# A change to a kernel

A Trainium2 kernel in Tile for eight cores. Each change is traced through the code before it is run; then its result is given, and at the end why.

## The inputs

From the reference program:

~~~python
D_MODEL = 1024
BATCH = 1
SEQ = 1024
DEPTH = 1
GRID_W = 64
CTX_LEN = 256
D_MIX = D_MODEL
D_CONV = D_MIX // 2
CONV_HEADS = 8
CONV_HEAD_DIM = D_CONV // CONV_HEADS
D_CONV_H = (CONV_HEADS // 2) * CONV_HEAD_DIM
D_SSM = D_MIX - D_CONV
SSM_GROUP = 16
SSM_GROUPS = D_SSM // SSM_GROUP
SSM_STATE = 64
D_IN = 3 * D_CONV + D_SSM
D_FF = 2816
N_MOD = 9
EPS = 1e-6
DT_MIN = 1e-3
DT_MAX = 1e-1
kernel_name = "hymba_style_conv_s5_macaron_dit_block"
_drawn_inputs = setup_float32
def setup_float32(seed: int = 0) -> dict:
    key = jax.random.key(0)
    ks = iter(jax.random.split(key, 40))
    f32 = jnp.float32
    def nrm(shape, scale):
        return scale * jax.random.normal(next(ks), shape, f32)
    def gain(shape):
        return 1.0 + nrm(shape, 0.05)
    L = DEPTH
    G, P, H = SSM_GROUPS, SSM_STATE, SSM_GROUP
    return {
        'x': nrm((BATCH, SEQ, D_MODEL), 1.0),
        'c': nrm((BATCH, D_MODEL), 1.0),
        'ctx': nrm((BATCH, CTX_LEN, D_MODEL), 1.0),
        'c_ctx': nrm((D_MODEL,), 1.0),
        'w_ada': nrm((L, D_MODEL, N_MOD * D_MODEL), 0.5 * D_MODEL ** -0.5),
        'b_ada': nrm((L, N_MOD * D_MODEL), 0.02),
        'ffn1_g_pre': gain((L, D_MODEL)),
        'ffn1_g_post': gain((L, D_MODEL)),
        'ffn1_w_gu': nrm((L, D_MODEL, 2 * D_FF), D_MODEL ** -0.5),
        'ffn1_w_down': nrm((L, D_FF, D_MODEL), D_FF ** -0.5),
        'mix_g_pre': gain((L, D_MODEL)),
        'mix_g_post': gain((L, D_MODEL)),
        'w_in': nrm((L, D_MODEL, D_IN), D_MODEL ** -0.5),
        'conv_w': nrm((L, 3, D_CONV), 3 ** -0.5),
        'ssm_lam_re': -0.5 + nrm((L, 2, G, P), 0.01),
        'ssm_lam_im': math.pi * jnp.arange(P, dtype=f32) + nrm((L, 2, G, P), 0.01),
        'ssm_log_dt': jax.random.uniform(next(ks), (L, 2, G), f32, math.log(DT_MIN), math.log(DT_MAX)),
        'ssm_b_re': nrm((L, 2, G, P, H), H ** -0.5),
        'ssm_b_im': nrm((L, 2, G, P, H), H ** -0.5),
        'ssm_c_re': nrm((L, 2, G, H, P), 0.5),
        'ssm_c_im': nrm((L, 2, G, H, P), 0.5),
        'ssm_d': nrm((L, D_SSM), 0.5),
        'w_glu': nrm((L, D_SSM, D_SSM), D_SSM ** -0.5),
        'b_glu': nrm((L, D_SSM), 0.02),
        'w_out': nrm((L, D_MIX, D_MODEL), D_MIX ** -0.5),
        'ffn2_g_pre': gain((L, D_MODEL)),
        'ffn2_g_post': gain((L, D_MODEL)),
        'ffn2_w_gu': nrm((L, D_MODEL, 2 * D_FF), D_MODEL ** -0.5),
        'ffn2_w_down': nrm((L, D_FF, D_MODEL), D_FF ** -0.5),
    }
def setup_float32(seed=0):
    import zlib
    import numpy as np
    out = dict(_drawn_inputs(seed))
    spreads = {}
    factors = {'ctx': 173.64,
     'c_ctx': 41.032,
     'ffn1_g_pre': 4.784,
     'ffn1_g_post': 6.721,
     'mix_g_post': 3.53,
     'ssm_lam_re': 200.0,
     'b_glu': 55.137,
     'ffn2_g_pre': 5.712,
     'ffn2_g_post': 7.574,
     'w_glu': 2.683,
     'ssm_lam_im': 3.648,
     'ssm_log_dt': 4.189,
     'ssm_b_re': 4.015,
     'ssm_b_im': 3.853,
     'ssm_c_re': 4.018,
     'ssm_c_im': 4.025}
    for name, (base, spread) in spreads.items():
        noise = np.random.default_rng([zlib.crc32(name.encode()), seed]).standard_normal(out[name].shape)
        drawn = base * np.exp(spread * noise) if base else spread * noise
        out[name] = jnp.asarray(drawn.astype(out[name].dtype))
    for name, factor in factors.items():
        out[name] = (out[name] * factor).astype(out[name].dtype)
    return out
def setup_inputs():
    return {k: jnp.asarray(v).astype(jnp.bfloat16) for k, v in setup_float32(0).items()}
~~~

## The kernel

This version passes the check below. Parts that the changes do not touch are left out, as marked.

~~~python
import math
import concourse.bass as bass
from concourse import mybir
from concourse.libnrt import CoreAddress, get_dma_mask_from_physical, logical_to_physical_core_id
from concourse.replica_groups import get_hbm_peer
BF = mybir.dt.bfloat16
F32 = mybir.dt.float32
I32 = mybir.dt.int32
AF = mybir.ActivationFunctionType
ALU = mybir.AluOpType
POOL = mybir.EngineType.Pool
P = 128
GROUPS = [list(range(8))]
EPS = 1e-6
MAGIC = 12582912.0
TWO_PI = 2.0 * math.pi
SIN_SCALE = TWO_PI * (1.0 - 3e-7)
NX, NC = 128, 32
NT = NX + NC
FG = [(0, 2), (2, 5), (5, 8), (8, 11)]
def input_shard_spec():
    c8 = ("core_a", "core_b", "hbm")
# ... lines 23 to 37 left out
class Kernel:
    def __init__(self, tc, ins, outs, pool, psum):
        self.tc, self.nc, self.ins, self.out = tc, tc.nc, ins, outs[0]
        self.pool, self.psum = pool, psum
        self.flip = 0
    def sb(self, shape, dtype, name, tag=None, bufs=1):
        if tag is None:
            return self.pool.tile(shape, dtype, name=name)
        return self.pool.tile(shape, dtype, name=name, tag=tag, bufs=bufs)
    def ps(self, shape, dtype, tag):
        return self.psum.tile(shape, dtype, name="ps_" + tag, tag=tag)
    def exchange(self, out, src, kind, pattern):
        with self.tc.collective(replica_groups=GROUPS, shared_outs=[out], sems=1) as cc:
            inc = cc.remote_dma_broadcast_einops(out, src, remote_sem=cc.sems[0], **{kind: pattern})
            cc.wait_inc(cc.sems[0], inc, acquire=[out])
    def to_peer(self, pairs, stream):
        tc = self.tc
        with tc.collective(replica_groups=GROUPS, shared_outs=[o for o, _ in pairs], sems=len(pairs), stream=stream) as cc:
            for arm in tc.SwitchCoreId([POOL], n=128):
                peer = get_hbm_peer(arm.pa)
                for (o, src), sem in zip(pairs, cc.sems):
                    cc.remote_dma(o, src, remote_sem=sem, pid=peer.peer_pid, routing_id=peer.peer_routing_id, dma_engine_mask=peer.peer_dma_mask)
            for (o, _), sem in zip(pairs, cc.sems):
                cc.wait_inc(sem, 16, acquire=[o])
    def rsqrt(self, v, shape, name, out=None):
        nc = self.nc
        y = self.sb(shape, F32, name + "_y")[:]
        t = self.sb(shape, F32, name + "_t")[:]
        nc.vector.tensor_scalar(out=y.bitcast(I32), in0=v.bitcast(I32), scalar1=1, scalar2=None, op0=ALU.arith_shift_right)
        nc.vector.tensor_scalar(out=y.bitcast(I32), in0=y.bitcast(I32), scalar1=-1.0, scalar2=float(0x5F3759DF), op0=ALU.mult, op1=ALU.add)
        for _ in range(2):
            nc.vector.scalar_tensor_tensor(out=t, in0=y, scalar=-0.5, in1=y, op0=ALU.mult, op1=ALU.mult)
            nc.vector.tensor_tensor(out=t, in0=t, in1=v, op=ALU.mult)
            nc.vector.scalar_tensor_tensor(out=y, in0=t, scalar=1.5, in1=y, op0=ALU.add, op1=ALU.mult)
        return y
    def evac(self, out, in_):
        self.flip ^= 1
        if self.flip:
            self.nc.scalar.copy(out=out, in_=in_)
        else:
            self.nc.vector.tensor_copy(out=out, in_=in_)
    def rms_scale(self, out, sums):
        t = self.sb([P, NT], F32, "rms", "rms", 2)[:, 0 : out.shape[-1]]
        self.nc.scalar.activation(out=t, in_=sums, func=AF.Sqrt, scale=1.0 / 1024.0, bias=self.eps[:])
        with self.nc.allow_low_precision(reason="the scale multiplies bf16 activations"):
            self.nc.vector.reciprocal(out=out, in_=t)
    def preload(self, func, after):
        t = self.sb([1, 1], F32, "preload", "preload", 2)
        self.nc.scalar.activation(out=t[:], in_=after, func=func, scale=0.0, bias=self.eps[0:1, :])
    def hold(self, tile_elem, after, engine=None):
        if after is not None:
            (engine or self.nc.gpsimd).tensor_copy(out=tile_elem, in_=after)
    def load_gu(self, name, h, i, after=None, engine=None):
        src = self.ins[name][0].rearrange("(k p) c -> p k c", p=P)
        a, b = FG[i]
        w = self.sb([P, 8, 2, 128 * (b - a)], BF, name + str(i), "gu%d" % i)
        self.hold(w[0:1, 0, 0, 0:1], after, engine)
        for j in range(2):
            self.nc.sync.dma_start(out=w[:, :, j, :], in_=src[:, :, bass.ds(h * 1408 + (j * 2816 + a * 128), 128 * (b - a))])
        return w
    def load_down(self, name, after=None):
        src = self.ins[name][0].rearrange("(f p) c -> p f c", p=P)
        tiles = []
        for i, (a, b) in enumerate(((0, 6), (6, 11))):
            w = self.sb([P, b - a, 1024], BF, name + str(i), "wd%d" % i)
            if i == 0:
                self.hold(w[0:1, 0, 0:1], after)
            self.nc.sync.dma_start(out=w[:], in_=src[:, a:b, :])
            tiles.append(w)
        return tiles
    def gate_up(self, rhs, n, wgu, then=None):
        nc = self.nc
        act = self.sb([P, 11, 2 * NT], BF, "ffn_act", "ffn_act")
        def mm(p, i, f, gu, k, j):
            cs = slice((f - FG[i][0]) * 128, (f - FG[i][0]) * 128 + 128)
            nc.tensor.matmul(p[:], lhsT=wgu[i][:, k, gu, cs], rhs=rhs(k, j), start=k == 0, stop=k == 7)
        def finish(pg, pu, f, cols):
            m = cols.stop - cols.start
            sg = self.sb([P, 2 * NT], BF, "ffn_sg", "ffn_sg", 2)
            nc.scalar.activation(out=sg[:, 0:m], in_=pg[:], func=AF.Silu)
            nc.vector.tensor_tensor(out=act[:, f, cols], in0=sg[:, 0:m], in1=pu[:], op=ALU.mult)
        work = [(0, None, 0)] + [(0, f, 1) for f in range(*FG[0])] + [(i, f, None) for i in (1, 2, 3) for f in range(*FG[i])]
        for step, (i, f, j) in enumerate(work):
            if f is None:
                fs = range(*FG[0])
# ... lines 123 to 138 left out
        self.preload(AF.Sqrt, act[0:1, 10, 0:1])
        return act
    def down_t(self, act, cols, wd, j):
        py = self.ps([P, 2, cols.stop - cols.start], F32, "y")
        for i in range(2):
            d = 2 * j + i
            for f in range(11):
                w = wd[0][:, f] if f < 6 else wd[1][:, f - 6]
                self.nc.tensor.matmul(py[:, i, :], lhsT=w[:, d * 128 : (d + 1) * 128], rhs=act[:, f, cols], start=f == 0, stop=f == 10)
        return py
    def down(self, act, cols, wd, half, plus=None):
        py = self.ps([P, 512], F32, "y")
        for f in range(11):
            w = wd[0][:, f] if f < 6 else wd[1][:, f - 6]
            self.nc.tensor.matmul(py[:], lhsT=act[:, f, cols], rhs=w[:, half * 512 : half * 512 + 512], start=f == 0, stop=f == 10 and not plus)
        if plus:
            self.nc.tensor.matmul(py[:], lhsT=plus[0][:], rhs=plus[1], start=False, stop=True)
        return py
    def add_normed(self, y, gp, x, name):
        nc, sb = self.nc, self.sb
        V = nc.vector
        ss = sb([P, 4], F32, name + "_ss")
        r = sb([P, 2], F32, name + "_r")
        z = sb([P, 2, 512], BF, name + "_z", "r_z")
        o = sb([P, 2, 512], BF, name + "_o", name + "_o")
        ys = [y(0), y(1)]
        for i in range(2):
            sqj = sb([P, 512], BF, name + "_sq", "A", 4)
            nc.scalar.activation(out=sqj[:], in_=ys[1 - i], func=AF.Square, accum_out=ss[:, 1 - i : 2 - i])
            V.tensor_tensor(out=z[:, i], in0=ys[i], in1=gp[:, 512 * i : 512 * i + 512], op=ALU.mult)
        V.tensor_tensor(out=ss[:, 0:1], in0=ss[:, 0:1], in1=ss[:, 1:2], op=ALU.add)
        self.rms_scale(r[:, 0:1], ss[:, 0:1])
        for i in range(2):
            V.scalar_tensor_tensor(out=o[:, i], in0=z[:, i], scalar=r[:, 0:1], in1=x[:, 512 * i : 512 * i + 512], op0=ALU.mult, op1=ALU.add)
            sqj = sb([P, 512], BF, name + "_sq", "A", 4)
            nc.scalar.activation(out=sqj[:], in_=o[:, i], func=AF.Square, accum_out=ss[:, 2 + i : 3 + i])
        V.tensor_tensor(out=ss[:, 2:3], in0=ss[:, 2:3], in1=ss[:, 3:4], op=ALU.add)
        self.rms_scale(r[:, 1:2], ss[:, 2:3])
        return o, r[:, 1:2]
    def spread(self, col, name, tag):
        bc = self.sb([P, 8, P], BF, name, tag)
        self.nc.gpsimd.tensor_copy(out=bc[:], in_=col.unsqueeze(2).to_broadcast([P, 8, P]))
        return bc
    def row_of(self, bc, ident, name):
        nc = self.nc
        o = self.sb([P, 1024], BF, name)
        for half in range(2):
            ps = self.ps([P, 4, P], F32, "u")
            for k in range(4):
                nc.tensor.matmul(ps[:, k, :], lhsT=bc[:, 4 * half + k, :], rhs=ident, start=True, stop=True)
            nc.scalar.copy(out=o[:, 512 * half : 512 * half + 512], in_=ps[:].rearrange("p k d -> p (k d)"))
        return o
    def keep_warm(self, rhs, n):
        p = self.ps([P, rhs.shape[-1]], F32, "g")
        for i in range(n):
            self.nc.tensor.matmul(p[:], lhsT=self.ones[:], rhs=rhs, start=True, stop=True)
    def build(self):
        tc, nc, ins, sb = self.tc, self.nc, self.ins, self.sb
        V = nc.vector
        pid = nc.sync.partition_id()
        hf = pid & 1
        gpid = nc.gpsimd.partition_id()
        ident = sb([P, P], BF, "ident")
        nc.gpsimd.memset(ident[:], 0.0)
        nc.gpsimd.affine_select(out=ident[:], in_=ident[:], pattern=[[-1, P]], base=0, channel_multiplier=1, compare_op=ALU.not_equal, fill=1.0)
        st2 = sb([64, P], BF, "st2")
        V.memset(st2[:], 0.0)
        self.ones = sb([P, P], BF, "ones")
        V.memset(self.ones[:], 1.0)
        self.eps = sb([P, 1], F32, "eps")
        V.memset(self.eps[:], EPS)
        warm = sb([P, 1], F32, "warm")
        nc.scalar.activation(out=warm[:], in_=self.ones[:, 0:1], func=AF.Silu)
        vec = sb([96, P], BF, "vec")
        dtr = sb([4, 2], BF, "dtr")
        wada = sb([P, 9216], BF, "wada", "wada")[:].rearrange("p (g k c) -> p g k c", k=8, g=3)
        wa = ins["w_ada"][0].rearrange("(k p) c -> p k c", p=P)
        a, q = nc.scalar, nc.gpsimd
        a.dma_start(out=st2[0:8, :], in_=ins["c"][0, :].rearrange("(k p) -> k p", p=P))
        a.dma_start(out=st2[8:16, :], in_=ins["c_ctx"][:].rearrange("(k p) -> k p", p=P))
        a.dma_start(out=dtr[:], in_=ins["ssm_log_dt"][0].rearrange("d g -> g d"))
        a.dma_start(out=vec[88:92, :], in_=ins["ssm_lam_re"][0].rearrange("d g p -> g d p"))
        a.dma_start(out=vec[92:96, :], in_=ins["ssm_lam_im"][0].rearrange("d g p -> g d p"))
        xo, xp = sb([P, 1024], BF, "xo", "xo"), sb([P, 1024], BF, "xp", "own")
        cc = sb([64, 1024], BF, "cc", "y")
        nc.sync.dma_start(out=xo[:], in_=ins["x"][0, bass.ds(hf * 128, 128), :])
        nc.sync.dma_start(out=xp[:], in_=ins["x"][0, bass.ds(hf * -128 + 128, 128), :])
        nc.sync.dma_start(out=cc[0:32, :], in_=ins["ctx"][0, bass.ds(hf * 32, 32), :])
        nc.sync.dma_start(out=cc[32:64, :], in_=ins["ctx"][0, bass.ds(hf * -32 + 32, 32), :])
        q.dma_start(out=vec[0:72, :], in_=ins["b_ada"][0, :].rearrange("(k p) -> k p", p=P))
        gains = ["ffn1_g_pre", "ffn1_g_post", "mix_g_pre", "mix_g_post", "ffn2_g_pre", "ffn2_g_post"]
        for i, nm in enumerate(gains[:2]):
            q.dma_start(out=vec[72 + 8 * i : 80 + 8 * i, :], in_=ins[nm][0, :].rearrange("(k p) -> k p", p=P))
        nc.sync.dma_start(out=wada[:, 0], in_=wa[:, :, bass.ds(pid * 384, 384)])
# ... lines 233 to 239 left out
        nc.sync.dma_start(out=st2[24:28, :], in_=ins["ssm_d"][0, :].rearrange("(g h) -> g h", h=16).unsqueeze(1).to_broadcast([4, 8, 16]))
        for i, nm in enumerate(gains[2:]):
            nc.sync.dma_start(out=st2[28 + 8 * i : 36 + 8 * i, :], in_=ins[nm][0, :].rearrange("(k p) -> k p", p=P))
        braw = [sb([P, 4, 16], BF, "braw%d" % i) for i in range(2)]
        craw = [sb([64, 2, 64], BF, "craw%d" % i) for i in range(2)]
        def load_rest():
            wgu1.extend(self.load_gu("ffn1_w_gu", hf, i) for i in (2, 3))
            for i, r in enumerate(("re", "im")):
                for d in range(2):
                    nc.sync.dma_start(out=braw[i][64 * d : 64 * d + 64, :, :], in_=ins["ssm_b_" + r][0, d].rearrange("g p h -> p g h"))
                nc.sync.dma_start(out=craw[i][:], in_=ins["ssm_c_" + r][0].rearrange("d g h p -> (g h) d p"))
            for g in (1, 2):
                nc.sync.dma_start(out=wada[:, g], in_=wa[:, :, bass.ds(pid * 384 + g * 3072, 384)])
            return self.load_down("ffn1_w_down")
        def ada_matmuls(g):
            pa = self.ps([P, 3, 2], F32, "m")
            for i in range(3):
                for k in range(8):
                    nc.tensor.matmul(pa[:, i, :], lhsT=wada[:, g, k, i * 128 : (i + 1) * 128], rhs=cs[:, k, :], start=k == 0, stop=k == 7)
            return pa
        def ada_send(g, pa):
            ma = sb([P, 6], F32, "ma%d" % g)
            V.tensor_copy(out=ma[:], in_=pa[:].rearrange("p i w -> p (i w)"))
            mr = sb([P, 8, 6], F32, "mr%d" % g)
            self.exchange(mr[:], ma[:], "repeat", "R p f -> S p R f")
            return mr
        def ada(g):
            return ada_send(g, ada_matmuls(g))
        def finish_ada(g, mr):
            md[g] = sb([P, 24, 2], F32, "md%d" % g)
            V.tensor_tensor(out=md[g][:], in0=mr[:].rearrange("p r (i w) -> p (r i) w", w=2), in1=vT[:, g * 24 : g * 24 + 24].unsqueeze(2).to_broadcast([P, 24, 2]), op=ALU.add)
        def pre_mods(g, w):
            gs = sb([P, 8], F32, "gs%d%d" % (g, w))
            V.scalar_tensor_tensor(out=gs[:], in0=md[g][:, 8:16, w], scalar=1.0, in1=gcols[2 * g], op0=ALU.add, op1=ALU.mult)
            sh = sb([P, 8], F32, "sh%d%d" % (g, w))
            V.tensor_copy(out=sh[:], in_=md[g][:, 0:8, w])
            return gs, sh
        def post_mods(g, w, scale):
            gp = sb([P, 8], F32, "gp%d%d" % (g, w))
            V.scalar_tensor_tensor(out=gp[:], in0=md[g][:, 16:24, w], scalar=scale, in1=gcols[2 * g + 1], op0=ALU.mult, op1=ALU.mult)
            return gp
        with tc.manual_schedule(engines={mybir.EngineType.PE, mybir.EngineType.DVE, mybir.EngineType.Activation, POOL}):
            self.keep_warm(self.ones[:], 24)
            pt = self.ps([P, 16], BF, "g")
            nc.tensor.transpose(pt[:], st2[0:16, :], ident[0:16, 0:16])
            cs = sb([P, 8, 2], BF, "cs")
            md = [None] * 3
            st3 = sb([4, P], BF, "st3")
            V.tensor_copy(out=st3[:].rearrange("g (d p) -> g d p", d=2), in_=dtr[:].unsqueeze(2).to_broadcast([4, 2, 64]))
            pdt = self.ps([P, 4], BF, "u")
            nc.tensor.transpose(pdt[:], st3[:], ident[0:4, 0:4])
            ss = sb([P, 3], F32, "ss")
            V.memset(ss[:], 1.0)
            rows = [(xo, 128), (xp, 128), (cc, 64)]
            for i, (t, n) in enumerate(rows):
                sqj = sb([P, 1024], BF, "sqj", "A", 4)
                if i == 1:
# ... lines 297 to 304 left out
            pv = self.ps([P, 96], BF, "y")
            nc.tensor.transpose(pv[:], vec[:], ident[0:96, 0:96])
            self.keep_warm(self.ones[:], 14)
            V.tensor_scalar(out=ss[:], in0=ss[:], scalar1=1.0 / 1024.0, scalar2=EPS, op0=ALU.mult, op1=ALU.add)
            rr = self.rsqrt(ss[:], [P, 3], "rr")
            V.tensor_copy(out=vT[:], in_=pv[:])
            pa0 = ada_matmuls(0)
            self.keep_warm(self.ones[:], 6)
            self.ssm_decay(vT, pdt)
            XT = sb([P, 8, 2, NT], BF, "XT", "XT")
            def transpose8(src, n, sink, tags="mm", warm=0):
                for half in range(2):
                    pt = self.ps([P, 4, P], BF, tags[half])
                    for k in range(4):
                        kk = half * 4 + k
                        nc.tensor.transpose(pt[:, k, 0:n], src[0:n, kk * 128 : (kk + 1) * 128], ident[0:n, 0:n])
                    if warm:
                        self.keep_warm(self.ones[:], warm)
                    sink(slice(half * 4, half * 4 + 4), pt)
            xns = []
            for i, (t, n) in enumerate(rows):
                xn = sb([P, 1024], BF, "xn", "A", 4)
                V.tensor_scalar(out=xn[0:n, :], in0=t[0:n, :], scalar1=rr[0:n, i : i + 1], scalar2=None, op0=ALU.mult)
                xns.append(xn)
            mr0 = ada_send(0, pa0)
            wgu1.append(self.load_gu("ffn1_w_gu", hf, 1, mr0[0:1, 0, 0:1]))
            for i, (t, n) in enumerate(rows):
                eng = ("dd", "ad", "ad")[i]
                def sink(k, p):
                    copy = nc.scalar.copy if eng[k.start // 4] == "a" else V.tensor_copy
                    if i < 2:
                        copy(out=XT[:, k, i, NC:NT], in_=p[:])
                    else:
                        copy(out=XT[:, k, :, 0:NC], in_=p[:, :, 0:64].rearrange("p k (j t) -> p k j t", j=2))
                transpose8(xns[i], n, sink, ("my", "um", "yu")[i], 5)
            self.keep_warm(self.ones[:], 6)
            wd1 = load_rest()
            finish_ada(0, mr0)
            gs0x, sh0x = pre_mods(0, 0)
            gs0c, sh0c = pre_mods(0, 1)
            for k in range(8):
                for sl, gs, sh in ((slice(NC, NT), gs0x, sh0x), (slice(0, NC), gs0c, sh0c)):
                    if k in (2, 4, 7):
                        nc.scalar.activation(out=XT[:, k, :, sl], in_=XT[:, k, :, sl], func=AF.Identity, scale=gs[:, k : k + 1], bias=sh[:, k : k + 1])
                    else:
                        V.tensor_scalar(out=XT[:, k, :, sl], in0=XT[:, k, :, sl], scalar1=gs[:, k : k + 1], scalar2=sh[:, k : k + 1], op0=ALU.mult, op1=ALU.add)
            xT = sb([P, 8, NT], BF, "xT")
            gp0, late = [], []
            def small_vectors():
                pt = self.ps([P, 60], BF, "m")
                nc.tensor.transpose(pt[:], st2[0:60, :], ident[0:60, 0:60])
                V.tensor_copy(out=s2T[:], in_=pt[:])
            params = self.ssm_params(ident, vT, s2T, braw, craw)
            part = lambda: next(params, None)
            then = {i: [part] for i in range(1, 12)}
            then[0] = [lambda: gp0.extend(post_mods(0, w, 0.5) for w in (0, 1)), small_vectors, part]
            then[7].append(lambda: late.append(ada(1)))
            then[8].append(lambda: late.append(ada(2)))
            act = self.gate_up(lambda k, j: XT[:, k].rearrange("p j t -> p (j t)") if j is None else XT[:, k, j], NT, wgu1, then)
            (gp0x, gp0c), (mr1, mr2) = gp0, late
            selB, selT = self.selB, self.selT
            snd1 = sb([P, 8, NT], BF, "snd1", "own")
            for j in range(4):
                py = self.down_t(act, slice(NT, 2 * NT), wd1, j)
                self.evac(snd1[:, 2 * j : 2 * j + 2, :], py[:])
                if j == 0:
                    transpose8(xo, 128, lambda k, p: self.evac(xT[:, k, NC:NT], p[:]))
                elif j == 1:
                    transpose8(cc, 32, lambda k, p: self.evac(xT[:, k, 0:NC], p[:, :, 0:32]))
# ... lines 374 to 383 left out
        GP, GS, SH = (sb([P, 8, NT], BF, n) for n in ("GP", "GS", "SH"))
        for t, vx, vc in ((GP, gp0x, gp0c), (GS, gs1x, gs1c), (SH, sh1x, sh1c)):
            nc.gpsimd.tensor_copy(out=t[:, :, NC:NT], in_=vx[:].unsqueeze(2).to_broadcast([P, 8, NX]))
            nc.gpsimd.tensor_copy(out=t[:, :, 0:NC], in_=vc[:].unsqueeze(2).to_broadcast([P, 8, NC]))
        bcs = self.spread(gp1x[:], "gp1bc", "row_bc"), self.spread(gp2x[:], "gp2bc", "xo")
        wi = ins["w_in"][0].rearrange("(k p) c -> p k c", p=P)
        win = [None] * 4
        wglu = None
        def load_win(sec, slot, after=None):
            w = sb([P, 6144 if slot else 4096], BF, "win%d" % sec, "gu%d" % slot)
            self.hold(w[0:1, 0:1], after)
            win[sec] = w[:, 0:4096].rearrange("p (k c) -> p k c", k=8)
            nc.sync.dma_start(out=win[sec], in_=wi[:, :, sec * 512 : sec * 512 + 512])
            return w
        for sec, slot in ((3, 0), (1, 1), (2, 2)):
            load_win(sec, slot)
# ... lines 400 to 403 left out
        nc.sync.dma_start(out=wglu, in_=ins["w_glu"][0].rearrange("(k p) c -> p k c", p=P))
        wout = sb([P, 8, 1024], BF, "wout", "wada")
        self.hold(wout[0:1, 0, 0:1], rc1[0:1, 0, 0:1])
        nc.sync.dma_start(out=wout[:], in_=ins["w_out"][0].rearrange("(k p) c -> p k c", p=P))
        with tc.manual_schedule(engines={mybir.EngineType.PE, mybir.EngineType.DVE, mybir.EngineType.Activation}):
            y1 = sb([P, 8, NT], BF, "y1", "y")
# ... lines 410 to 414 left out
            TH = (slice(0, 80), slice(80, 160))
            tots = [self.ps([P, 80], F32, "m") for _ in TH]
            tot2 = [self.ps([P, 80], F32, "u") for _ in TH]
            def bc(i, t, n=4):
                return r12[:, i, TH[t]].unsqueeze(1).to_broadcast([P, n, 80])
            def add_sums(tot, sq, t, ks):
                for i in ks:
                    nc.tensor.matmul(tot[t][:], lhsT=self.ones[:], rhs=sq[:, i, TH[t]], start=i == 0, stop=i == 7)
            def finish_y(t, j, py):
                k, c = slice(2 * j, 2 * j + 2), TH[t]
                V.tensor_tensor(out=y1[:, k, c], in0=rc1[:, k, c], in1=py[:], op=ALU.add)
                nc.scalar.activation(out=sq[:, k, c], in_=y1[:, k, c], func=AF.Square)
                V.tensor_tensor(out=z[:, k, c], in0=y1[:, k, c], in1=GP[:, k, c], op=ALU.mult)
            def scale(tot, i, t):
                self.rms_scale(r12[:, i, TH[t]], tot[t][:])
            def add_residual(t, j):
                c, k = TH[t], slice(4 * j, 4 * j + 4)
                V.tensor_tensor(out=z[:, k, c], in0=z[:, k, c], in1=bc(0, t), op=ALU.mult)
                V.tensor_tensor(out=x1[:, k, c], in0=z[:, k, c], in1=xT[:, k, c], op=ALU.add)
                nc.scalar.activation(out=sq[:, k, c], in_=x1[:, k, c], func=AF.Square)
                nc.gpsimd.tensor_tensor(out=h[:, k, c], in0=x1[:, k, c], in1=GS[:, k, c], op=ALU.mult)
            def modulated(t):
                c = TH[t]
                V.tensor_tensor(out=h[:, :, c], in0=h[:, :, c], in1=bc(1, t, 8), op=ALU.mult)
                V.tensor_tensor(out=h[:, :, c], in0=h[:, :, c], in1=SH[:, :, c], op=ALU.add)
            def down_own(t, j):
                return self.down_t(act, TH[t], wd1, j)
            for j in range(4):
                py = down_own(0, j)
                finish_y(0, j, py)
                if j:
                    add_sums(tots, sq, 0, (2 * j - 2, 2 * j - 1))
            py = down_own(1, 0)
            add_sums(tots, sq, 0, (6, 7))
            scale(tots, 0, 0)
            finish_y(1, 0, py)
            py = down_own(1, 1)
            finish_y(1, 1, py)
            add_residual(0, 0)
            py = down_own(1, 2)
            finish_y(1, 2, py)
            add_residual(0, 1)
            py = down_own(1, 3)
            finish_y(1, 3, py)
            add_sums(tots, sq, 1, range(8))
            add_sums(tot2, sq, 0, range(8))
            scale(tots, 0, 1)
            pm = self.within_chunk(0)
            add_residual(1, 0)
            add_residual(1, 1)
            scale(tot2, 1, 0)
            modulated(0)
            add_sums(tot2, sq, 1, range(8))
            scale(tot2, 1, 1)
            sndu = sb([64, 8, NT], BF, "sndu", "snd", 2)
            def project_u(t):
                pu = self.ps([P, 4, 80], F32, "y")
                for i in range(4):
                    for k in range(8):
                        nc.tensor.matmul(pu[:, i, :], lhsT=win[3][:, k, 128 * i : 128 * i + 128], rhs=h[:, k, TH[t]], start=k == 0, stop=k == 7)
                return pu
            def split_u(t, pu):
                for b in range(2):
                    (nc.scalar.copy if b else V.tensor_copy)(out=sndu[:, b::2, TH[t]], in_=pu[64 * b : 64 * b + 64])
            pu = project_u(0)
            modulated(1)
            split_u(0, pu)
            split_u(1, project_u(1))
            self.chunk_matrix(pm, ident, s2T, 0)
            rcvu = sb([64, 8, NT], BF, "rcvu", "rcv", 1)
            self.exchange(rcvu[:], sndu[:], "rearrange", "R p S f -> S p R f")
            def w_in_conv(sec, name):
                pc = self.ps([P, 4, NX], F32, "y")
                for a in range(4):
                    for k in range(8):
                        c0 = a * 128
                        nc.tensor.matmul(pc[:, a, :], lhsT=win[sec][:, k, c0 : c0 + 128], rhs=h[:, k, NC:NT], start=k == 0, stop=k == 7)
                o = sb([P, 4, NX], BF, name, "rc" if name == "vv" else name)
                nc.scalar.copy(out=o[:], in_=pc[:])
                return o
            cg = w_in_conv(1, "cg")
            self.preload(AF.Gelu_apprx_tanh, cg[0:1, 0, 0:1])
            Uf = sb([P, 4, 160], BF, "Uf")
            uv = rcvu[:].rearrange("p r (c s) -> p (r c) s", s=8)
            for j in range(2):
                pu = self.ps([P, 2, 160], F32, "m")
                for i in range(2):
                    for s in range(8):
                        nc.tensor.matmul(pu[:, i, :], lhsT=selB[:, 2 * j + i, 112 - 16 * s : 240 - 16 * s], rhs=uv[:, :, s], start=s == 0, stop=s == 7)
                pr = pu[:].rearrange("p i (r c) -> p i r c", c=20)
                g = slice(2 * j, 2 * j + 2)
                nc.scalar.copy(out=Uf[:, g, 0:32].rearrange("p i (r c) -> p i r c", c=4), in_=pr[:, :, :, 0:4])
                V.tensor_copy(out=Uf[:, g, 32:160].rearrange("p i (r c) -> p i r c", c=16), in_=pr[:, :, :, 4:20])
            vs = [self.state_inputs(Uf, j) for j in range(2)]
            t11 = self.rotate(vs[1], 1, 1, nc.gpsimd)
            gs0 = [self.scan(self.rotate(vs[0], 0, i, V), 0, i) for i in range(2)]
            t01 = self.rotate(vs[1], 1, 0, V)
            vv = w_in_conv(2, "vv")
            sndc = sb([64, 8, NX], BF, "sndc", "snd", 2)
            for b in range(2):
                sl = slice(64 * b, 64 * b + 64)
                V.tensor_tensor(out=sndc[:, b::2, :], in0=cg[sl], in1=vv[sl], op=ALU.mult)
            rcvc = sb([64, 18, 64], BF, "rcvc")
            nc.gpsimd.memset(rcvc[:, 0:18:17], 0.0)
            self.exchange(rcvc[:, 1:17].rearrange("p (r a) t -> p r (a t)", r=8), sndc[:], "rearrange", "R p S f -> S p R f")
            st0 = self.unrotate(gs0, 0, nc.gpsimd)
            gs1 = [self.scan(t01, 1, 0), self.scan(t11, 1, 1)]
            st1 = self.unrotate(gs1, 1, V)
            bg = w_in_conv(0, "bg")
            pm = self.within_chunk(1)
            self.chunk_matrix(pm, ident, s2T, 1)
            gp1row, gp2row = (self.row_of(b, ident[:], n) for b, n in zip(bcs, ("gp1row", "gp2row")))
            x1t = sb([P, 1024], BF, "x1t", "xo")
            for half in range(2):
                pt = self.ps([P, 4, P], BF, "m")
                for k in range(4):
                    nc.tensor.transpose(pt[:, k, :], x1[:, 4 * half + k, NC:NT], ident[:])
                nc.scalar.copy(out=x1t[:, 512 * half : 512 * half + 512], in_=pt[:].rearrange("p k d -> p (k d)"))
            yg = sb([P, 4, 128], BF, "ge_y")
            self.readout(Uf, st0, yg, 0)
            sndv = sb([64, 8, NX], BF, "sndv", "snd", 2)
            dg = self.dg
            for half in range(2):
                pc = self.ps([64, 8, 64], F32, "g")
                r0 = 1 + 8 * half
                nc.tensor.matmul(pc[:], lhsT=dg[:, 0, :], rhs=rcvc[:, r0 : r0 + 8, :], start=True, stop=False)
                nc.tensor.matmul(pc[:, :, 1:64], lhsT=dg[:, 1, :], rhs=rcvc[:, r0 : r0 + 8, 0:63], start=False, stop=False)
                nc.tensor.matmul(pc[:, :, 0:63], lhsT=dg[:, 2, :], rhs=rcvc[:, r0 : r0 + 8, 1:64], start=False, stop=False)
                nc.tensor.matmul(pc[:], lhsT=dg[:, 3, :], rhs=rcvc[:, r0 - 1 : r0 + 7, :], start=False, stop=False)
                nc.tensor.matmul(pc[:], lhsT=dg[:, 4, :], rhs=rcvc[:, r0 + 1 : r0 + 9, :], start=False, stop=True)
                if half == 0:
                    self.readout(Uf, st1, yg, 1)
                (V.tensor_copy if half else nc.scalar.copy)(out=sndv[:, 4 * half : 4 * half + 4, :], in_=pc[:].rearrange("p (s a) t -> p s (a t)", a=2))
            rcvv = sb([64, 8, NX], BF, "rcvv")
            self.exchange(rcvv[:], sndv[:], "rearrange", "R p S f -> S p R f")
            sndy = sb([64, 8, NX], BF, "sndy", "snd", 2)
            sy = sndy[:].rearrange("p s (c t) -> p t (s c)", t=8)
            for th in range(2):
                pt = self.ps([64, 4, 128], F32, "u")
                for t in range(4):
                    for g in range(4):
                        nc.tensor.matmul(pt[:, t, :], lhsT=selT[:, 4 * th + t, 48 - 16 * g : 112 - 16 * g], rhs=yg[:, g, :], start=g == 0, stop=g == 3)
                (V.tensor_copy if th else nc.scalar.copy)(out=sy[:, 4 * th : 4 * th + 4, :], in_=pt[:])
            rcvy = sb([64, 8, NX], BF, "rcvy", "rcv", 1)
            self.exchange(rcvy[:], sndy[:], "rearrange", "R p S f -> S p R f")
            wgu2 = [self.load_gu("ffn2_w_gu", hf, i, rcvy[0:1, 0, 0:1]) for i in range(3)]
            mixr = sb([P, 8, NX], BF, "mixr", "mix", 2)
            mixv = sb([P, 8, NX], BF, "mixv", "mix", 2)
            bgl = sb([P, 4], F32, "bgl")
            V.tensor_scalar(out=bgl[:], in0=s2T[:, 16:20], scalar1=0.5, scalar2=None, op0=ALU.mult)
            for b in range(2):
                sl = slice(64 * b, 64 * b + 64)
                V.tensor_copy(out=mixr[sl, 0:4], in_=rcvv[:, b::2])
            V.tensor_tensor(out=mixv[:, 0:4, :], in0=mixr[:, 0:4, :], in1=bg[:], op=ALU.mult)
            po = [self.ps([P, 512], F32, "y") for _ in range(2)]
            def w_out(k):
                for half in range(2):
                    nc.tensor.matmul(po[half][:], lhsT=mixv[:, k], rhs=wout[:, k, half * 512 : half * 512 + 512], start=k == 0, stop=k == 7)
            V.tensor_copy(out=mixr[0:64, 4:8], in_=rcvy[:, 0::2])
            V.tensor_copy(out=mixr[64:128, 4:8], in_=rcvy[:, 1::2])
            sg = sb([P, 4, P], BF, "sig", "A", 4)
            for m in range(4):
                pz = self.ps([P, P], F32, ("g", "u")[m % 2])
                for k in range(4):
                    nc.tensor.matmul(pz[:], lhsT=wglu[:, k, m * 128 : (m + 1) * 128], rhs=mixr[:, 4 + k, :], start=k == 0, stop=k == 3)
                nc.scalar.activation(out=sg[:, m, :], in_=pz[:], func=AF.Tanh, bias=bgl[:, m : m + 1])
                V.scalar_tensor_tensor(out=mixv[:, 4 + m], in0=sg[:, m], scalar=1.0, in1=mixr[:, 4 + m], op0=ALU.add, op1=ALU.mult)
            self.preload(AF.Sqrt, sg[0:1, 3, 0:1])
            for k in range(8):
                w_out(k)
            self.keep_warm(wout[:, 0, 0:512], 20)
            x2, rx2 = self.add_normed(lambda i: po[i][:], gp1row, x1t, "m2")
            self.preload(AF.Silu, rx2[0:1])
            H2 = sb([P, 2, 8, NX], BF, "H2", "XT")
            x2f = x2[:].rearrange("p i d -> p (i d)")
            diag = sb([P, P], BF, "diag")
            V.tensor_scalar(out=diag[:], in0=ident[:], scalar1=rx2, scalar2=None, op0=ALU.mult)
            pts = []
            for half in range(2):
                pt = self.ps([P, 4, P], F32, "m")
                for k in range(4):
                    kk = 4 * half + k
                    nc.tensor.matmul(pt[:, k, :], lhsT=x2f[:, kk * 128 : (kk + 1) * 128], rhs=diag[:], start=True, stop=True)
                pts.append(pt)
            for k in range(4):
                nc.scalar.activation(out=H2[:, 0, k + 4, :], in_=pts[1][:, k, :], func=AF.Identity, scale=gs2x[:, k + 4 : k + 5], bias=sh2x[:, k + 4 : k + 5])
                V.tensor_scalar(out=H2[:, 0, k, :], in0=pts[0][:, k, :], scalar1=gs2x[:, k : k + 1], scalar2=sh2x[:, k : k + 1], op0=ALU.mult, op1=ALU.add)
        self.to_peer([(H2[:, 1], H2[:, 0])], "gather")
        wgu2.append(self.load_gu("ffn2_w_gu", hf, 3, H2[0:1, 1, 0, 0:1]))
        wd2 = self.load_down("ffn2_w_down", H2[0:1, 1, 0, 0:1])
        with tc.manual_schedule(engines={mybir.EngineType.PE}):
            act = self.gate_up(lambda k, j: H2[:, :, k, :] if j is None else H2[:, j, k, :], NX, wgu2)
        snd2 = sb([P, 1024], BF, "snd2", "own")
        for half in range(2):
            py = self.down(act, slice(NX, 2 * NX), wd2, half)
            self.evac(snd2[:, 512 * half : 512 * half + 512], py[:])
        rc2 = sb([P, 1024], BF, "rc2", "rc")
        self.to_peer([(rc2[:], snd2[:])], "f2")
        oall = [sb([P, 7, 512], BF, "oall%d" % i, ("wada", "gu1")[i]) for i in range(2)]
        ss, r = sb([P, 2], F32, "m3_ss"), sb([P, 1], F32, "m3_r")
        z = sb([P, 2, 512], BF, "m3_z", "r_z")
        x3 = sb([P, 2, 512], BF, "x3", "h")
        with tc.manual_schedule(engines={mybir.EngineType.PE, mybir.EngineType.DVE, mybir.EngineType.Activation}):
            pys = []
            for i in range(2):
                py = self.down(act, slice(0, NX), wd2, i, (ident, rc2[:, 512 * i : 512 * i + 512]))
                sqj = sb([P, 512], BF, "m3_sq", "A", 4)
                nc.scalar.activation(out=sqj[:], in_=py[:], func=AF.Square, accum_out=ss[:, i : i + 1])
                if i == 0:
                    V.tensor_tensor(out=z[:, 0], in0=py[:], in1=gp2row[:, 0:512], op=ALU.mult)
            V.tensor_tensor(out=ss[:, 0:1], in0=ss[:, 0:1], in1=ss[:, 1:2], op=ALU.add)
            V.tensor_tensor(out=z[:, 1], in0=py[:], in1=gp2row[:, 512:1024], op=ALU.mult)
            self.rms_scale(r[:], ss[:, 0:1])
            V.scalar_tensor_tensor(out=x3[:, 0], in0=z[:, 0], scalar=r[:], in1=x2[:, 0], op0=ALU.mult, op1=ALU.add)
            zs = sb([P, 512], BF, "m3_zs", "A", 4)
            nc.scalar.mul(zs[:], z[:, 1], r[:])
            V.tensor_tensor(out=x3[:, 1], in0=zs[:], in1=x2[:, 1], op=ALU.add)
        rows = [self.out[0, :, 512 * i : 512 * i + 512].rearrange("(r t) d -> t r d", t=128) for i in range(2)]
        with tc.collective(replica_groups=GROUPS, shared_outs=[o[:] for o in oall], sems=2, stream="out") as cc:
            for arm in tc.SwitchCoreId([POOL, mybir.EngineType.SP], n=128):
# ... lines 635 to 638 left out
                if rank == 0:
                    cc.wait_entry_barrier(synchronizes=[o[:] for o in oall])
                    for i in range(2):
                        nc.sync.dma_start(out=rows[i][:, 0], in_=x3[:, i])
                for i, (o, sem) in enumerate(zip(oall, cc.sems)):
                    if rank:
                        cc.remote_dma(o[:, rank - 1], x3[:, i], remote_sem=sem, pid=first.pnc, routing_id=first.rid, dma_engine_mask=masks[rank])
# ... lines 646 to 648 left out
    def ssm_decay(self, vT, pdt):
        nc, sb = self.nc, self.sb
        G = nc.gpsimd
        dt, self.a, self.b = (sb([P, 4], F32, "p_" + n) for n in ("dt", "a", "b"))
        kv = self.kv = sb([P, 11], F32, "kv")
        G.iota(kv[0:64, 0:9], pattern=[[1, 9]], base=0, channel_multiplier=0, allow_small_or_imprecise_dtypes=True)
        G.iota(kv[64:128, 0:9], pattern=[[-1, 9]], base=8, channel_multiplier=0, allow_small_or_imprecise_dtypes=True)
        G.memset(kv[:, 9:10], 1.0)
        G.memset(kv[:, 10:11], 8.0)
# ... lines 658 to 664 left out
    def ssm_params(self, ident, vT, s2T, braw, craw):
        nc, sb = self.nc, self.sb
        V = nc.vector
        def tt(o, a, b, op):
            V.tensor_tensor(out=o, in0=a, in1=b, op=op)
        def ts(o, a, s1, s2, o0, o1):
            V.tensor_scalar(out=o, in0=a, scalar1=s1, scalar2=s2, op0=o0, op1=o1) if s2 is not None else V.tensor_scalar(out=o, in0=a, scalar1=s1, scalar2=None, op0=o0)
        self.selB = sb([64, 4, 240], BF, "selB")
        nc.gpsimd.memset(self.selB[:], 0.0)
        nc.gpsimd.tensor_copy(out=self.selB[:, :, 112:128], in_=ident[0:64, 0:64].rearrange("p (g h) -> p g h", g=4))
        self.selT = sb([P, 8, 112], BF, "selT")
        nc.gpsimd.memset(self.selT[:], 0.0)
        nc.gpsimd.tensor_scalar(out=self.selT[:, :, 48:64], in0=ident[:].rearrange("p (t h) -> p t h", t=8), scalar1=0.5, scalar2=None, op0=ALU.mult)
        dg = self.dg = sb([64, 5, 64], BF, "dg")
        cw = sb([64, 5], F32, "cw")
# ... lines 680 to 683 left out
        for i in range(5):
            V.tensor_scalar(out=dg[:, i, :], in0=ident[0:64, 0:64], scalar1=cw[:, i : i + 1], scalar2=None, op0=ALU.mult)
        yield
        lr, li = vT[:, 88:92], vT[:, 92:96]
        s4 = lambda n: sb([P, 4], F32, "p_" + n)
        a, b, mag = self.a, self.b, self.mag
        def frac(dst, src, add, scratch=None):
            t = scratch if scratch is not None else sb(list(dst.shape), F32, "fr%d" % self.nfr, "fr%d" % dst.shape[-1], 1)
            self.nfr += 1
            if add:
                ts(dst, src, add, None, ALU.add, None)
            elif dst is not src:
                V.tensor_copy(out=dst, in_=src)
            ts(t[:], dst, MAGIC, None, ALU.add, None)
            ts(t[:], t[:], MAGIC, None, ALU.subtract, None)
            tt(dst, dst, t[:], ALU.subtract)
# ... lines 700 to 714 left out
        tanh_a, sh2 = s4("tha"), s4("sh2")
        nc.scalar.activation(out=tanh_a[:], in_=a[:], func=AF.Tanh, scale=0.5)
        nc.scalar.activation(out=sn[:], in_=fs[:], func=AF.Sin, scale=SIN_SCALE)
        nc.scalar.activation(out=cs[:], in_=fc[:], func=AF.Sin, scale=SIN_SCALE)
        nc.scalar.activation(out=sh2[:], in_=phs[:], func=AF.Sin, scale=SIN_SCALE / 2.0)
        nv = sb([P, 160], F32, "nv")
        nc.gpsimd.iota(nv[:], pattern=[[1, 160]], base=0, channel_multiplier=0, allow_small_or_imprecise_dtypes=True)
        self.rho = sb([P, 4, 160], F32, "rho")
        nc.gpsimd.tensor_copy(out=self.rho[:], in_=mag[:, :, 10:11].to_broadcast([P, 4, 160]))
        nc.gpsimd.memset(self.rho[:, :, 0:1], 0.0)
        self.Z = sb([P, 4, 240], BF, "Zr"), sb([P, 4, 240], BF, "Zi")
        W = self.W = [sb([P, 4, 17, 16], BF, "W%d" % i) for i in range(2)]
# ... lines 727 to 735 left out
        yield
        nc.scalar.activation(out=self.sinT[:], in_=f1[:], func=AF.Sin, scale=SIN_SCALE)
        nc.scalar.activation(out=self.nsinT[:], in_=f1[:], func=AF.Sin, scale=-SIN_SCALE)
        frac(f2[:], np_[:], 0.25, f0)
# ... lines 740 to 774 left out
        C = []
# ... lines 776 to 781 left out
        def products(lre, lim, x, y, nm):
            bl = lambda t: t.unsqueeze(3).to_broadcast([P, 4, 9, 16])
            bx = lambda t: t[:].unsqueeze(2).to_broadcast([P, 4, 9, 16])
            q = [sb([P, 4, 9, 16], F32, "cm_%s%d" % (nm, i), "A", 4) for i in range(4)]
            for i, (l, v) in enumerate(((lre, x), (lim, y), (lim, x), (lre, y))):
                V.tensor_tensor(out=q[i][:], in0=bl(l), in1=bx(v), op=ALU.mult)
            return q
        yield
        F, B = slice(0, 64), slice(64, 128)
# ... lines 791 to 819 left out
        yield
    def within_chunk(self, half):
        Zr, Zi = self.Z
        pm = self.ps([P, 2, P], F32, "g")
        for gg in range(2):
            g = 2 * half + gg
            for s in range(8):
                for i, (z, w) in enumerate(((Zr, self.W[0]), (Zi, self.W[1]))):
                    self.nc.tensor.matmul(pm[:, gg, :], lhsT=z[:, g, 112 - 16 * s : 240 - 16 * s], rhs=w[:, g, 8 - s : 16 - s, :].rearrange("p t h -> p (t h)"), start=s == 0 and i == 0, stop=s == 7 and i == 1)
        return pm
    def chunk_matrix(self, pm, ident, s2T, half):
        if half == 0:
            self.M = self.sb([P, 4, P], BF, "Mx")
        for gg in range(2):
            g = 2 * half + gg
            self.nc.vector.scalar_tensor_tensor(out=self.M[:, g, :], in0=ident[:], scalar=s2T[:, 24 + g : 25 + g], in1=pm[:, gg, :], op0=ALU.mult, op1=ALU.add)
    def state_inputs(self, Uf, j):
        nc, sb = self.nc, self.sb
# ... lines 838 to 849 left out
    def rotate(self, v, j, i, E):
        gs = slice(2 * j, 2 * j + 2)
        ta, tb = (self.sb([P, 2, 160], BF, "rot%d%d%s" % (i, j, n), "rot", 8) for n in "ab")
        E.tensor_tensor(out=ta[:], in0=v[i][:], in1=self.cosT[:, gs], op=ALU.mult)
        E.tensor_tensor(out=tb[:], in0=v[1 - i][:], in1=(self.nsinT if i else self.sinT)[:, gs], op=ALU.mult)
        E.tensor_tensor(out=ta[:], in0=ta[:], in1=tb[:], op=ALU.add)
        return ta
    def scan(self, t, j, i):
        g = self.sb([P, 2, 160], BF, "gs%d%d" % (i, j))
        fl = lambda x: x.rearrange("p g n -> p (g n)")
        self.nc.vector.tensor_tensor_scan(out=fl(g[:]), data0=fl(self.rho[:, 2 * j : 2 * j + 2]), data1=fl(t[:]), initial=0.0, op0=ALU.mult, op1=ALU.add)
        return g
    def unrotate(self, gs, j, E):
        p = self.sb([P, 4, 2, 128], BF, "prd%d" % j, ("n_pr", "r_z")[j])
        gr, gi = (g[:, :, 31:159] for g in gs)
        co, si, ns = (t[:, 2 * j : 2 * j + 2, 31:159] for t in (self.cosT, self.sinT, self.nsinT))
        for i, (a, b) in enumerate(((gr, co), (gi, ns), (gr, si), (gi, co))):
            E.tensor_tensor(out=p[:, i], in0=a, in1=b, op=ALU.mult)
        return p
    def readout(self, Uf, st, yg, j):
        nc = self.nc
        py = self.ps([P, 2, 128], F32, "y")
        for gg in range(2):
            g = 2 * j + gg
            nc.tensor.matmul(py[:, gg, :], lhsT=self.M[:, g, :], rhs=Uf[:, g, 32:160], start=True, stop=False)
            for i in range(4):
                w = self.W[i // 2]
                nc.tensor.matmul(py[:, gg, :], lhsT=w[:, g, 9:17].rearrange("p t h -> p (t h)"), rhs=st[:, i, gg, :], start=False, stop=False)
                nc.tensor.matmul(py[:, gg, :], lhsT=w[:, g, 0:8].rearrange("p t h -> p (t h)"), rhs=st[:, i, gg, ::-1], start=False, stop=i == 3)
        nc.scalar.activation(out=yg[:, 2 * j : 2 * j + 2, :], in_=py[:], func=AF.Gelu_apprx_tanh)
def kernel(tc, ins, outs):
    with tc.tile_pool(name="sb", bufs=1) as pool, tc.tile_pool(name="ps", bufs=2, space=bass.MemoryType.PSUM) as psum:
        with tc.manual_schedule(engines={mybir.EngineType.SP}):
            Kernel(tc, ins, outs, pool, psum).build()
~~~

## The check

Each version is built for the chip and then run in the instruction-level simulator with its race detector on. The run must end, and the outputs must be finite and agree with the reference within bounds. A version can fail by a data race, a semaphore race, a deadlock, NaN or inf, wrong values, a read of memory that it has not written, or a refusal by the build. The simulator fills memory that was never written with NaN and refuses most reads of bytes that still belong to an earlier tile. Tile gives a tile its slot at its first write; tiles of one tag take their slots in the order in which the code first writes them, while other ready work may be reordered; a deadlock over slots is found when the kernel is built.

## Change 1, to the kernel above

~~~diff
--- before.py
+++ after.py
@@ -179,14 +179,18 @@
         bc = self.sb([P, 8, P], BF, name, tag)
         self.nc.gpsimd.tensor_copy(out=bc[:], in_=col.unsqueeze(2).to_broadcast([P, 8, P]))
         return bc
-    def row_of(self, bc, ident, name):
-        nc = self.nc
+    def row_sums(self, bc, ident, tag):
+        halves = []
+        for half in range(2):
+            ps = self.ps([P, 4, P], F32, tag)
+            for k in range(4):
+                self.nc.tensor.matmul(ps[:, k, :], lhsT=bc[:, 4 * half + k, :], rhs=ident, start=True, stop=True)
+            halves.append(ps)
+        return halves
+    def row_of(self, halves, name):
         o = self.sb([P, 1024], BF, name)
-        for half in range(2):
-            ps = self.ps([P, 4, P], F32, "u")
-            for k in range(4):
-                nc.tensor.matmul(ps[:, k, :], lhsT=bc[:, 4 * half + k, :], rhs=ident, start=True, stop=True)
-            nc.scalar.copy(out=o[:, 512 * half : 512 * half + 512], in_=ps[:].rearrange("p k d -> p (k d)"))
+        for half, ps in enumerate(halves):
+            self.nc.scalar.copy(out=o[:, 512 * half : 512 * half + 512], in_=ps[:].rearrange("p k d -> p (k d)"))
         return o
     def keep_warm(self, rhs, n):
         p = self.ps([P, rhs.shape[-1]], F32, "g")
@@ -459,10 +463,10 @@
             add_sums(tots, sq, 1, range(8))
             add_sums(tot2, sq, 0, range(8))
             scale(tots, 0, 1)
+            scale(tot2, 1, 0)
             pm = self.within_chunk(0)
             add_residual(1, 0)
             add_residual(1, 1)
-            scale(tot2, 1, 0)
             modulated(0)
             add_sums(tot2, sq, 1, range(8))
             scale(tot2, 1, 1)
@@ -520,10 +524,8 @@
             st0 = self.unrotate(gs0, 0, nc.gpsimd)
             gs1 = [self.scan(t01, 1, 0), self.scan(t11, 1, 1)]
             st1 = self.unrotate(gs1, 1, V)
-            bg = w_in_conv(0, "bg")
             pm = self.within_chunk(1)
             self.chunk_matrix(pm, ident, s2T, 1)
-            gp1row, gp2row = (self.row_of(b, ident[:], n) for b, n in zip(bcs, ("gp1row", "gp2row")))
             x1t = sb([P, 1024], BF, "x1t", "xo")
             for half in range(2):
                 pt = self.ps([P, 4, P], BF, "m")
@@ -558,6 +560,8 @@
             rcvy = sb([64, 8, NX], BF, "rcvy", "rcv", 1)
             self.exchange(rcvy[:], sndy[:], "rearrange", "R p S f -> S p R f")
             wgu2 = [self.load_gu("ffn2_w_gu", hf, i, rcvy[0:1, 0, 0:1]) for i in range(3)]
+            bg = w_in_conv(0, "bg")
+            gp1row = self.row_of(self.row_sums(bcs[0], ident[:], "g"), "gp1row")
             mixr = sb([P, 8, NX], BF, "mixr", "mix", 2)
             mixv = sb([P, 8, NX], BF, "mixv", "mix", 2)
             bgl = sb([P, 4], F32, "bgl")
@@ -582,7 +586,7 @@
             self.preload(AF.Sqrt, sg[0:1, 3, 0:1])
             for k in range(8):
                 w_out(k)
-            self.keep_warm(wout[:, 0, 0:512], 20)
+            self.keep_warm(wout[:, 0, 0:512], 16)
             x2, rx2 = self.add_normed(lambda i: po[i][:], gp1row, x1t, "m2")
             self.preload(AF.Silu, rx2[0:1])
             H2 = sb([P, 2, 8, NX], BF, "H2", "XT")
@@ -590,6 +594,7 @@
             diag = sb([P, P], BF, "diag")
             V.tensor_scalar(out=diag[:], in0=ident[:], scalar1=rx2, scalar2=None, op0=ALU.mult)
             pts = []
+            gp2 = self.row_sums(bcs[1], ident[:], "y")
             for half in range(2):
                 pt = self.ps([P, 4, P], F32, "m")
                 for k in range(4):
@@ -599,6 +604,7 @@
             for k in range(4):
                 nc.scalar.activation(out=H2[:, 0, k + 4, :], in_=pts[1][:, k, :], func=AF.Identity, scale=gs2x[:, k + 4 : k + 5], bias=sh2x[:, k + 4 : k + 5])
                 V.tensor_scalar(out=H2[:, 0, k, :], in0=pts[0][:, k, :], scalar1=gs2x[:, k : k + 1], scalar2=sh2x[:, k : k + 1], op0=ALU.mult, op1=ALU.add)
+            gp2row = self.row_of(gp2, "gp2row")
         self.to_peer([(H2[:, 1], H2[:, 0])], "gather")
         wgu2.append(self.load_gu("ffn2_w_gu", hf, 3, H2[0:1, 1, 0, 0:1]))
         wd2 = self.load_down("ffn2_w_down", H2[0:1, 1, 0, 0:1])
~~~

### Trace

Step 1. The hunks, in diff order.
- `row_of` is split: `row_sums` does the eight matmuls into two PSUM tiles of a given tag, and `row_of` does the ACT copies into a [P, 1024] BF tile.
- `scale(tot2, 1, 0)` moves ahead of `within_chunk(0)` and `add_residual(1, ...)`; it touches r12, tag "rms" (2 buffers) and PSUM tag "u".
- `bg = w_in_conv(0, "bg")` leaves its place after `st1`; so do both `row_of` calls, which stood before `x1t`.
- `bg` and gp1row reappear after the `wgu2` loads, using PSUM tags "y" and "g".
- `keep_warm` goes from 20 to 16.
- `gp2 = self.row_sums(bcs[1], ident[:], "y")` appears after `add_normed`; gp2row is copied after the H2 loop.

Step 2. The split of `row_of`. Each tile is [P, 4, 128] F32, 512 × 4 = 2048 bytes, exactly one bank. `row_sums` holds two tiles before any copy, and the PSUM pool has `bufs=2` per tag, so both fit. Each matmul has start and stop set and disjoint columns k*128 to k*128+127. The start of k = 1 clears written-bits in the bank but not data, as the Trainium skill's PSUM page states, and nothing accumulates. The operands are BF in SBUF and the copy runs on ACT, which may read PSUM. No fault here.

Step 3. The moved `scale(tot2, 1, 0)`. Are its sums complete? `add_sums(tot2, sq, 0, range(8))` is written two lines earlier, and its sq inputs for TH[0] come from `add_residual(0, 0)` and `add_residual(0, 1)`, both before it. The output `r12[:, 1, 0:80]` is first read by `modulated(0)`, still later. The "rms" tag takes its next tile after the one of `scale(tots, 0, 1)`; each is released by its own reciprocal, so two slots suffice. Closed by those reciprocals.

Step 4. `bg` moved. It reads `win[0]` and `h[:, k, NC:NT]`, and writes a PSUM tile of tag "y".
- Tag "y": the two `readout` tiles come before it and are freed by their Gelu activations; the `po` pair comes after it, and `bg`'s tile is freed by its `nc.scalar.copy`.
- `h`: its printed later user of the tag is `x3`, first written near the end of the program, after `bg` has read.
- `bg` itself is read by `V.tensor_tensor(out=mixv[:, 0:4, :], ..., in1=bg[:])`, written after the new call.
- `win[0]`: the load is in the left-out lines 400 to 403, so its slot is not visible. The `wgu2` loads for gu0 to gu2 are now written before this read. If `win[0]` sat in one of those slots, the new load would wait for the `bg` matmuls, which do not themselves need `wgu2`. That point stays unproved and bears no weight.

Step 5. gp1row. `bcs[0]` is in tag "row_bc", and no printed line gives that tag another tile. PSUM tag "g" order: the two `pc` conv tiles, freed by the sndv copies; then the gp1 pair, freed by the gp1row copies; then `pz` for m = 0 and m = 2; then `keep_warm`. PE may wait for ACT at `pz`, but the gp1row copies stand ahead of the Tanh activations on ACT, so they can run. The readers of gp1row are in `add_normed`, later. Closed.

Step 6. gp2 reads `bcs[1]` after `add_normed`. Who owns that memory by then? The line is
`bcs = self.spread(gp1x[:], "gp1bc", "row_bc"), self.spread(gp2x[:], "gp2bc", "xo")`.
So `bcs[1]` is a tile of tag "xo", and `sb` with a tag defaults to `bufs=1`. A second tile of that tag is
`x1t = sb([P, 1024], BF, "x1t", "xo")`.
Sizes agree: 8 × 128 × 2 = 2048 bytes and 1024 × 2 = 2048 bytes. The order of first writes in "xo" is `xo`, then gp2bc (Pool, in `spread`), then `x1t` (ACT, `nc.scalar.copy(out=x1t[:, 512 * half : ...])`).
Before the change both `row_of` calls were written ahead of `x1t`, so gp2bc's last reader was issued earlier on PE and the slot came free. Now its last readers are the eight matmuls of `row_sums(bcs[1], ident[:], "y")`, far after the first write of `x1t`.

Step 7. Does a cycle follow, or only a late release? The block has `tc.manual_schedule(engines={PE, DVE, Activation})`, so ACT and PE keep code order. Following the waits:
- ACT's first `x1t` copy (half 0) needs the only "xo" slot, so it waits for gp2bc's release, which needs all eight gp2 matmuls.
- The gp2 matmuls stand on PE behind `w_out(k)` for k = 0 to 7. For k = 4, `lhsT=mixv[:, 4]` is written from `sg[:, 0]`, the output of `nc.scalar.activation(out=sg[:, m, :], ..., func=AF.Tanh, ...)`.
- That Tanh is on ACT, behind the `x1t` copy. So are the Gelu activations of `readout`, and the `nc.scalar.copy` into `sndy` for th = 0, without which rcvy never arrives.
So the ACT copy waits on PE gp2, PE gp2 on w_out, w_out on Tanh, and Tanh on the same ACT copy. The cycle is closed.

Step 8. Could another route release the slot? Moving the matmuls earlier on PE is excluded by the manual order. Letting `x1t` take gp2bc's bytes early is excluded because a release depends on every accessor, the gp2 matmuls among them. A second slot does not exist with `bufs=1`. There is also a direct dependence: `add_normed(..., gp1row, x1t, "m2")` reads `x1t` for `o`, and PE's later `x2f` matmuls need it, though the cycle needs no more than step 7.

Step 9. The remaining places. gp2's PSUM tag "y" needs the two `po` tiles freed; their readers are the Square and z lines of `add_normed`, so that wait alone would be met. gp2row is copied before the final `z` lines read it. `keep_warm` at 16 keeps the same tile and operands, and nothing reads its result.

Step 10. Ranking. The one fault found is the slot cycle on tag "xo"; it involves printed lines only and holds on every schedule, since both engines are in manual order. No data can be overwritten, because the write of `x1t` is never admitted. The forecast is a deadlock over slots, found while the kernel is being built, before any value is computed.

Verdict before the run: it deadlocks (chance of passing: 3 in 100).

### Result

The version deadlocked.

~~~text
concourse.bass_interp.DeadlockException: Deadlock detected!
Tile x1t_1871 (needed by I-1877, InstTensorCopy from kernel.py::534) is waiting for a slot of tag 'xo' of pool 'sb' (bufs=1); all of that tag's slots are held by gp2bc_1098.
If the tiles on a line above must be live at the same time, raise bufs= for their tag or give some of them another tag.
Core 0, ins I-1883, InstTensorCopy from kernel.py::534 deadlocked waiting for instruction I-1877, InstTensorCopy from kernel.py::534 to start in instruction I-1883
Core 0, ins I-1904, InstActivation from kernel.py::885 deadlocked waiting for instruction I-1883, InstTensorCopy from kernel.py::534 to start in instruction I-1904
Core 0, ins I-1931, InstActivation from kernel.py::885 deadlocked waiting for instruction I-1904, InstActivation from kernel.py::885 to start in instruction I-1931
Core 0, ins I-1932, InstTensorCopy from kernel.py::549 deadlocked waiting for instruction I-1931, InstActivation from kernel.py::885 to start in instruction I-1932
Core 0, ins I-1943, InstRemoteDMABroadcastHostgenTriggerAnt from kernel.py::51 deadlocked waiting for instruction I-1932, InstTensorCopy from kernel.py::549 to complete in instruction I-1943
Core 0, ins I-1944, InstRemoteWaitInc from kernel.py::52 deadlocked waiting for instruction I-1943, InstRemoteDMABroadcastHostgenTriggerAnt from kernel.py::51 to complete in instruction I-1944
Core 0, ins I-1947, InstMatmult from kernel.py::558 deadlocked waiting for instruction I-1904, InstActivation from kernel.py::885 to complete in instruction I-1947
Core 0, ins I-1948, InstMatmult from kernel.py::558 deadlocked waiting for instruction I-1904, InstActivation from kernel.py::885 to complete in instruction I-1948
Core 0, ins I-1948, InstMatmult from kernel.py::558 deadlocked waiting for instruction I-1947, InstMatmult from kernel.py::558 to start in instruction I-1948
Core 0, ins I-1949, InstMatmult from kernels/ti
~~~

## Trying a fix

Steps 6 and 7 already found this. Tile x1t_1871, first written by I-1877 at kernel.py::534, wants the only 'xo' slot (bufs=1), held by gp2bc_1098. Behind it wait I-1883, both Gelu activations at 885 (I-1904, I-1931), the sndy copy I-1932 and the exchange; the message is then cut.

~~~diff
--- before.py
+++ after.py
@@ -527,5 +527,5 @@
             pm = self.within_chunk(1)
             self.chunk_matrix(pm, ident, s2T, 1)
-            x1t = sb([P, 1024], BF, "x1t", "xo")
+            x1t = sb([P, 1024], BF, "x1t", "y")
             for half in range(2):
                 pt = self.ps([P, 4, P], BF, "m")
~~~

The SBUF tag "y" already holds y1, 8 × 160 × 2 = 2560 bytes, so x1t's 2048 bytes add no space. The readers of y1 are in finish_y, ahead of x1t on ACT and DVE, and no later printed tile uses that tag. gp2bc keeps "xo" until its late matmuls. What remains is the unseen slot of win[0]: a wgu2 load may wait for bg, but the bg matmuls need no wgu2. PSUM tag "y" is another pool. Chance of passing: 88 in 100.

The patched version passed the check.

The run confirms that `x1t` in SBUF tag "y" ends the deadlock, with every hunk of the change kept; no hunk was tested alone, and the patched version was not run on a chip. The try misnames I-1932: line 549 of kernel.py is the copy into `sndv`, the first one on ACT, so the exchange named behind it is the one into rcvv; the copy into `sndy` comes later in the code. The patch cures the fault. It gives up no part of the change: `x1t` now waits for `y1`, whose printed uses in `finish_y` come earlier anyway. A separate tag for gp2bc would also break the cycle, but it takes another 2048 bytes per partition, which the pool, already near the limit of about 208 KiB, does not have.

## Why change 1 failed

The rule comes from the code (`bufs=1`, manual order) and from the message: a tag's slot must be released before its next tile is first written, so that write must not stand ahead, in the engines' written order, of work that the release needs. Before the change, both `row_of` calls stood before `x1t`, so the last reads of gp2bc were issued first and the slot came free.

On a chip. The build stops while the instructions are being ordered, so no program exists and nothing reaches a chip.

The trace in hindsight. Steps 6 and 7 decided it, and they hold.

Step 4 is unsupported, though not shown false, in "`h`: its printed later user of the tag is `x3`, first written near the end": `x3` is in tag "h", but the line that creates the tile `h` and its tag is left out, so no printed line shows that they share one.

Step 4's doubt about `win[0]` rested on left-out lines and was marked so. It is settled in favour of the change, since the patched version keeps that move and passes.

To carry over. When the reads of a tile are moved later, find the next tile that needs its slot (with `bufs=1`, the next tile of its tag) and check that its first write does not have to come before those reads through the engines' written order.
